# A change to a kernel

A Trainium2 kernel in Tile for eight cores. Each change is traced through the code before it is run; then its result is given, and at the end why.

## The inputs

From the reference program:

~~~python
D_MODEL = 1024
BATCH = 1
SEQ = 256
DEPTH = 1
RET_HEADS = 4
RET_QK_DIM = 64
RET_V_DIM = 128
RET_CHUNK = 128
RET_WIDTH = RET_HEADS * RET_V_DIM
MOBA_HEADS = 8
MOBA_HEAD_DIM = 64
MOBA_WIDTH = MOBA_HEADS * MOBA_HEAD_DIM
MOBA_BLOCK = 256
MOBA_TOPK = 3
MOBA_QBLOCK = 64
REL_BUCKETS = 32
REL_MAX_DIST = 128
D_FF = -(-8 * D_MODEL // (3 * 256)) * 256
MIX_WIDTH = RET_WIDTH + MOBA_WIDTH
IN_COLS = 2 * RET_HEADS * RET_QK_DIM + 2 * RET_WIDTH + 3 * MOBA_WIDTH
EPS = 1e-6
ROPE_BASE = 10000.0
kernel_name = "hybrid_retention_moba_sandwich_block"
_drawn_inputs = setup_float32
def setup_float32(seed: int = 0) -> dict:
    key = jax.random.key(0)
    ks = jax.random.split(key, 12)
    f32 = jnp.float32
    def w(k, shape, fan_in):
        return jax.random.normal(k, shape, f32) * fan_in ** -0.5
    def gain(k):
        return 1.0 + 0.02 * jax.random.normal(k, (DEPTH, D_MODEL), f32)
    return {
        "x": jax.random.normal(ks[0], (BATCH, SEQ, D_MODEL), f32),
        "w_in": w(ks[1], (DEPTH, D_MODEL, IN_COLS), D_MODEL),
        "w_out": w(ks[2], (DEPTH, MIX_WIDTH, D_MODEL), MIX_WIDTH),
        "pre_mix_norm": gain(ks[3]),
        "post_mix_norm": gain(ks[4]),
        "pre_ffn_norm": gain(ks[5]),
        "post_ffn_norm": gain(ks[6]),
        "rel_bias": 0.5 * jax.random.normal(ks[7], (REL_BUCKETS, MOBA_HEADS), f32),
        "w_gate": w(ks[8], (DEPTH, D_MODEL, D_FF), D_MODEL),
        "w_up": w(ks[9], (DEPTH, D_MODEL, D_FF), D_MODEL),
        "w_down": w(ks[10], (DEPTH, D_FF, D_MODEL), D_FF),
    }
def setup_float32(seed=0):
    import zlib
    import numpy as np
    out = dict(_drawn_inputs(seed))
    spreads = {}
    factors = {'post_mix_norm': 3.484, 'pre_ffn_norm': 3.235, 'post_ffn_norm': 4.753}
    for name, (base, spread) in spreads.items():
        noise = np.random.default_rng([zlib.crc32(name.encode()), seed]).standard_normal(out[name].shape)
        drawn = base * np.exp(spread * noise) if base else spread * noise
        out[name] = __import__('jax').numpy.asarray(drawn.astype(out[name].dtype))
    for name, factor in factors.items():
        out[name] = (out[name] * factor).astype(out[name].dtype)
    return out
def setup_inputs():
    return {k: jnp.asarray(v).astype(jnp.bfloat16) for k, v in setup_float32(0).items()}
~~~

## The kernel

This version passes the check below.

~~~python
import math
import numpy as np
import ml_dtypes
import concourse.bass as bass
from concourse import mybir
from concourse.libnrt import PhysicalAddress, get_dma_mask_from_physical, logical_to_physical_core_id
BF = mybir.dt.bfloat16
F32 = mybir.dt.float32
ACTF = mybir.ActivationFunctionType
ALU = mybir.AluOpType
AX = mybir.AxisListType
ENG = mybir.EngineType
EPS = 1e-6
def input_shard_spec():
    c8 = ("core_a", "core_b", "hbm")
    return {
        "w_gate": (None, None, c8),
        "w_up": (None, None, c8),
        "w_down": (None, c8, None),
    }
def _consts():
    bf = ml_dtypes.bfloat16
    p = np.arange(128)
    half = 32
    inv = 10000.0 ** (-np.arange(half, dtype=np.float64) / half)
    pos = np.arange(256, dtype=np.float64)
    ang = pos[None, :] * inv[:, None]
    c, s = np.cos(ang), np.sin(ang)
    cos = np.concatenate([c, c, c / 8, c / 8], 0)
    sin = np.concatenate([s, -s, s / 8, -s / 8], 0)
    lg = np.log1p(-np.exp(np.linspace(math.log(1 / 32), math.log(1 / 512), 4)))
    ret = np.zeros((4, 128, 512), np.float32)
    for h in range(4):
        dq = np.exp((pos - 128) * lg[h])
        d = np.concatenate([np.tile(dq, (64, 1)), np.tile(1.0 / dq, (64, 1))], 0)
        ret[h] = np.concatenate([cos * d, sin * d], 1)
    n = 255 - np.arange(384)
    nn = np.maximum(n, 0)
    nf = np.maximum(nn, 1).astype(np.float32)
    large = 16 + (np.log(nf / np.float32(16)) / np.float32(math.log(128 / 16)) * np.float32(16)).astype(np.int32)
    large = np.minimum(large, 31)
    buck = np.where(nn < 16, nn, large)
    hot = np.zeros((33, 384), np.float32)
    m = np.arange(384)
    hot[buck, m] = np.where(n >= 0, 1.0, 0.0)
    hot[32, m] = np.where(n >= 0, 0.0, -1e30)
    sel = np.zeros((4, 192), np.float32)
    sel[p // 32, p] = 1.0
    sel[p[0:64] % 4, 128 + p[0:64]] = 1.0
    return sel.astype(bf), ret.astype(bf), hot.astype(bf)
def kernel(tc, ins, outs):
    nc = tc.nc
    out = outs[0]
    names = ("sel", "ret", "hot")
    C = {k: nc.inline_tensor(a, "c_" + k) for k, a in zip(names, _consts())}
    x = ins["x"][0]
    w_in = ins["w_in"][0]
    w_out = ins["w_out"][0]
    with (
        tc.sbuf_pool(name="sb", bufs=1) as sb,
        tc.tile_pool(name="ps", bufs=1, space=bass.MemoryType.PSUM) as psp,
        tc.manual_schedule(engines={ENG.PE, ENG.Activation, ENG.DVE, ENG.SP}),
    ):
        def S(name, shape, dt=BF):
            return sb.tile(shape, dt, name=name, tag=name)
        def P(name, bank, shape, dt=F32):
            return psp.tile(shape, dt, name=name, tag=f"bank{bank}")
        x_sb = S("x_sb", [128, 2, 1024])
        win = S("win", [128, 8, 384])
        ident = S("ident", [128, 128])
        anti = S("anti", [128, 128])
        bsum = S("bsum", [128, 128], F32)
        esel = S("esel", [128, 4, 64])
        sel = S("sel", [4, 192])
        bs16 = S("bs16", [64, 64], F32)
        g2 = S("g2", [64, 256])
        g4 = S("g4", [4, 3, 256])
        rtab = S("rtab", [128, 512])
        swap = S("swap", [128, 128])
        mask = S("mask", [128, 128])
        hot = S("hot", [33, 384])
        rb = S("rb", [33, 8])
        g1r = S("g1r", [8, 128])
        wout = S("wout", [128, 8, 1024])
        wgu = S("wgu", [128, 8, 704])
        wd = S("wd", [128, 3, 1024])
        xs = S("xs", [128, 256])
        gn = S("gn", [128, 2, 256])
        eps = S("eps", [128, 1], F32)
        ones = S("ones", [128, 128])
        identf = S("identf", [128, 128], F32)
        junk = S("junk", [128, 512])
        def act(out, in_, f, **k):
            return nc.scalar.activation(out, in_, f, **k)
        def rsqrt(dst, src, n, tmp):
            act(tmp, src, ACTF.Ln, scale=1.0 / n, bias=eps[0:src.shape[0], :])
            act(dst, tmp, ACTF.Exp, scale=-0.5)
        mm = nc.tensor.matmul
        jp = P("jp", 7, [128, 512])
        def warm(n, cols=256):
            for _ in range(n):
                mm(jp[:, 0:cols], lhsT=junk[:, 0:128], rhs=junk[:, 0:cols], start=True, stop=True)
        nc.vector.memset(rb[:], 1.0)
        xv = x.rearrange("(t p) f -> p t f", p=128)
        wv = w_in.rearrange("(k p) c -> p k c", p=128)
        wo = w_out.rearrange("(r p) n -> p r n", p=128)
        nc.sync.dma_start(out=x_sb[:, 0, :], in_=xv[:, 0, :])
        nc.scalar.dma_start(out=g1r[:], in_=ins["pre_mix_norm"].rearrange("o (k p) -> (o k) p", p=128))
        nc.scalar.dma_start(out=x_sb[:, 1, :], in_=xv[:, 1, :])
        nc.gpsimd.dma_start(out=hot[:], in_=C["hot"][:, :])
        nc.scalar.dma_start(out=rb[0:32, :], in_=ins["rel_bias"][:, :])
        nc.scalar.preload_act_table_set("natural_log_exp_and_others")
        for dst, base, mult, step, cmpop in ((ident, 0, 1, -1, ALU.is_equal), (identf, 0, 1, -1, ALU.is_equal),
                                             (anti, -127, 1, 1, ALU.is_equal), (mask, 0, -1, 1, ALU.is_ge)):
            nc.gpsimd.memset(dst[:], 1.0)
            nc.gpsimd.affine_select(out=dst[:], in_=dst[:], compare_op=cmpop, fill=0.0, base=base,
                                    pattern=[[step, 128]], channel_multiplier=mult)
            if dst is identf:
                nc.gpsimd.dma_start(out=sel[:], in_=C["sel"][:, :])
                for i, nm in enumerate(("post_mix_norm", "pre_ffn_norm", "post_ffn_norm")):
                    nc.gpsimd.dma_start(out=g4[:, i, :], in_=ins[nm].rearrange("o (q f) -> (o q) f", q=4))
        def hit(view, base, pattern):
            nc.gpsimd.affine_select(out=view, in_=view, compare_op=ALU.not_equal, fill=fillv, base=base,
                                    pattern=pattern, channel_multiplier=1)
        nc.gpsimd.memset(bsum[:], 0.0)
        fillv = 1.0 / 1024
        for i in range(4):
            hit(bsum[:].rearrange("p (b c) -> p b c", b=4), -32 * i, [[0, 4], [-1, 32]])
        nc.gpsimd.memset(bs16[:], 1.0 / 1024)
        for base, mult, step in ((0, 1, -4), (3, -1, 4)):
            b4 = bs16[:].rearrange("p (a q) -> p a q", q=4)
            nc.gpsimd.affine_select(out=b4, in_=b4, compare_op=ALU.is_ge, fill=0.0, base=base,
                                    pattern=[[step, 16], [0, 4]], channel_multiplier=mult)
        nc.gpsimd.memset(esel[:], 0.0)
        fillv = 1.0
        for q in range(4):
            eq = esel[:, q, :].rearrange("p (a z) -> p z a", z=4)[:, q, :]
            for i in range(8):
                hit(eq, -16 * i, [[-1, 16]])
        nc.vector.memset(junk[:], 0.0)
        nc.vector.memset(eps[:], EPS)
        nc.vector.memset(ones[:], 1.0)
        warm(6)
        sw4 = swap[:].rearrange("p (b s c) -> p b s c", b=2, s=2)
        id4 = ident[:].rearrange("p (b s c) -> p b s c", b=2, s=2)
        for i in range(2):
            nc.vector.tensor_copy(sw4[:, :, i, :], id4[:, :, 1 - i, :])
        pid = nc.partition_id()
        j4 = pid % 4
        mixT = S("mixT", [128, 8, 32])
        mf = mixT[:].rearrange("p s f -> p (s f)")
        def own(arm):
            pick = S(f"pick{arm}", [128, 32])
            nc.vector.tensor_copy(pick[:], ident[:, bass.ds(j4 * 32, 32)])
            xsp = P(f"xsp{arm}", 2, [128, 256])
            def go():
                for q in range(4):
                    mm(xsp[32 * q:32 * q + 32, :], lhsT=pick[:], rhs=x_sb[:, arm, 256 * q:256 * q + 256],
                       start=True, stop=True)
                return lambda: nc.vector.tensor_copy(xs[:], xsp[:])
            return go
        def front(arm, mid=None, bve=None):
            def N(s):
                return f"{s}_{arm}"
            ss = S(N("ss"), [128, 2], F32)
            sq = S(N("sq"), [128, 1024])
            lr = S(N("lr"), [128, 2], F32)
            r1 = S(N("r1"), [128, 2], F32)
            warm(5)
            hT = S(N("hT"), [128, 8, 256])
            xt = [P(N(f"xt{i}"), (4, 5, 3, 6)[i], [128, 2, 256], BF) for i in range(4)]
            g1 = S(N("g1"), [128, 8], F32)
            def xT(t, ks):
                for k in ks:
                    nc.tensor.transpose(xt[k // 2][:, k % 2, t * 128:t * 128 + 128],
                                        x_sb[:, t, k * 128:k * 128 + 128], ident[:])
            xT(0, range(8))
            g1p = P(N("g1p"), 2, [128, 8], BF)
            nc.tensor.transpose(g1p[:], g1r[:], ident[0:8, 0:8])
            nc.vector.tensor_copy(g1[:], g1p[:])
            xT(1, range(4))
            if arm == 1:
                mid()
            xT(1, range(4, 8))
            for t in range(2):
                act(sq[:], x_sb[:, t, :], ACTF.Square, accum_out=ss[:, t:t + 1])
            if arm == 1:
                bve()
            for k in (0, 1, 2, 3, 4, 5, 7, 6):
                if k < 6 + arm:
                    nc.vector.tensor_scalar(hT[:, k, :], xt[k // 2][:, k % 2, :], g1[:, k:k + 1], None, ALU.mult)
                else:
                    act(hT[:, k, :], xt[k // 2][:, k % 2, :], ACTF.Copy, scale=g1[:, k:k + 1])
            rsqrt(r1[:], ss[:], 1024, lr[:])
            A = P(N("A"), 0, [128, 256])
            B = P(N("B"), 1, [128, 256])
            V = [P(N(f"V{t}"), 2 * (1 - t), [128, 128]) for t in range(2)] if arm == 0 else P(N("V"), 2, [128, 2, 128])
            rbp = P(N("rbp"), 3, [128, 256])
            rbc = S(N("rbc"), [128, 256], F32)
            oA, oB, oV = (0, 256, 128) if arm == 0 else (0, 128, 256)
            def pA(T, o, kk):
                for k in range(kk, kk + 4):
                    mm(T[:], lhsT=win[:, k, o:o + 128], rhs=hT[:, k, :], start=k == 0, stop=k == 7)
            def pV(kk):
                for k in range(kk, kk + 4):
                    for t in range(2):
                        mm(V[t][:] if arm == 0 else V[:, t, :], lhsT=hT[:, k, t * 128:t * 128 + 128],
                           rhs=win[:, k, oV:oV + 128], start=k == 0 and t * arm == 0, stop=k == 7 and (t == 1 or arm == 0))
            def pR():
                for t in range(2):
                    rt = r1[:, t:t + 1]
                    mm(rbp[:, t * 128:t * 128 + 128],
                       lhsT=bass.AP(tensor=rt.tensor, offset=rt.offset, ap=[rt.ap[0], [0, 128]]),
                       rhs=identf[:], start=True, stop=True)
                act(rbc[:], rbp[:], ACTF.Copy)
            v = S(N("v"), [128, 2, 128])
            def vevac():
                act(v[:, 0, :], V[0][:], ACTF.Copy, scale=r1[:, 0:1])
                nc.vector.tensor_scalar(v[:, 1, :], V[1][:], r1[:, 1:2], None, ALU.mult)
            pA(A, oA, 0)
            if arm == 0:
                pA(A, oA, 4)
                pR()
            else:
                pA(B, oB, 0)
                pA(A, oA, 4)
                pR()
                pA(B, oB, 4)
            return (A, B, V, rbc, v, vevac, r1, lambda: pA(B, oB, 0), lambda: pA(B, oB, 4),
                    lambda: pV(0), lambda: pV(4))
        with tc.If(pid < 4) as cmp:
            for o, c in ((0, 0), (64, 256)):
                nc.sync.dma_start(out=win[:, :, o:o + 64], in_=wv[:, :, bass.ds(j4 * 64 + c, 64)])
            nc.sync.dma_start(out=rtab[:], in_=C["ret"][bass.ds(j4, 1), :, :].rearrange("o p f -> (o p) f"))
            for o, c in ((256, 1024), (128, 512)):
                for kk in (0, 4):
                    nc.sync.dma_start(out=win[:, kk:kk + 4, o:o + 128],
                                      in_=wv[:, kk:kk + 4, bass.ds(j4 * 128 + c, 128)])
            A, B, V, rbc, v, vevac, r1, B0, B4, V0, V4 = front(0)
            ab = S("ab", [128, 2, 256])
            for i in range(2):
                nc.vector.tensor_tensor(ab[:, i, :], A[:], rtab[:, i * 256:i * 256 + 256], ALU.mult)
            B0()
            qk = [P(f"qk{i}", 4 + i, [64, 256]) for i in range(2)]
            for i in range(2):
                mm(qk[i][:], lhsT=ident[:, i * 64:i * 64 + 64], rhs=ab[:, 0, :], start=True, stop=False)
            for i in range(2):
                mm(qk[i][:], lhsT=swap[:, i * 64:i * 64 + 64], rhs=ab[:, 1, :], start=False, stop=True)
            B4()
            V0()
            qs = S("qs", [64, 256])
            ks = S("ks", [64, 256])
            nc.vector.tensor_tensor(qs[:], qk[0][:], rbc[0:64, :], ALU.mult)
            act(ks[:], qk[1][:], ACTF.Copy)
            gr = S("gr", [128, 256], F32)
            nc.vector.tensor_tensor(gr[:], B[:], rbc[:], ALU.mult)
            eg = S("eg", [128, 256], F32)
            grc = S("grc", [128, 256], F32)
            nc.vector.tensor_scalar(grc[:], gr[:], -40.0, None, ALU.max)
            std = P("std", 6, [128, 2, 128])
            sto = P("sto", 3, [128, 128])
            mm(std[:, 0, :], lhsT=ks[:, 0:128], rhs=qs[:, 0:128], start=True, stop=False)
            mm(std[:, 1, :], lhsT=ks[:, 128:256], rhs=qs[:, 128:256], start=False, stop=True)
            mm(sto[:], lhsT=ks[:, 0:128], rhs=qs[:, 128:256], start=True, stop=True)
            V4()
            sd = S("sd", [128, 2, 128])
            so = S("so", [128, 128])
            for t in range(2):
                nc.vector.scalar_tensor_tensor(sd[:, t, :], std[:, t, :], r1[:, t:t + 1], mask[:], ALU.mult, ALU.mult)
            act(so[:], sto[:], ACTF.Copy, scale=r1[:, 0:1])
            act(eg[:], grc[:], ACTF.Exp, scale=-1.0)
            vevac()
            act(eg[:], eg[:], ACTF.Ln, bias=1.0)
            orp = [P(f"orp{t}", 4 + t, [128, 128]) for t in range(2)]
            mm(orp[0][:], lhsT=v[:, 0, :], rhs=sd[:, 0, :], start=True, stop=True)
            mm(orp[1][:], lhsT=v[:, 0, :], rhs=so[:], start=True, stop=False)
            mm(orp[1][:], lhsT=v[:, 1, :], rhs=sd[:, 1, :], start=False, stop=True)
            osq = S("osq", [128, 2, 128])
            ssp = [P(f"ssp{t}", 1 + 2 * t, [128, 128]) for t in range(2)]
            og = S("og", [128, 256], F32)
            lro = S("lro", [128, 256], F32)
            rro = S("rro", [128, 256], F32)
            cols = [slice(128 * t, 128 * t + 128) for t in range(2)]
            gox = own(0)
            for t in range(2):
                act(osq[:, t, :], orp[t][:], ACTF.Square)
                mm(ssp[t][:], lhsT=ones[:], rhs=osq[:, t, :], start=True, stop=True)
                nc.vector.tensor_tensor(og[:, cols[t]], gr[:, cols[t]], orp[t][:], ALU.mult)
            gox = gox()
            warm(7)
            act(eg[:], eg[:], ACTF.Exp, scale=-1.0)
            for t in range(2):
                act(lro[:, cols[t]], ssp[t][:], ACTF.Ln, scale=1.0 / 128, bias=eps[:])
            nc.vector.tensor_tensor(og[:], og[:], eg[:], ALU.mult)
            for t in range(2):
                act(rro[:, cols[t]], lro[:, cols[t]], ACTF.Exp, scale=-0.5)
                nc.vector.tensor_tensor(mf[:, cols[t]], og[:, cols[t]], rro[:, cols[t]], ALU.mult)
            gox()
        with cmp.Else():
            for kk in (0, 4):
                for g in range(2):
                    nc.sync.dma_start(out=win[:, kk:kk + 4, 128 * g:128 * g + 128],
                                      in_=wv[:, kk:kk + 4, bass.ds(j4 * 128 + 1536 + 512 * g, 128)])
            def vload(kk):
                nc.sync.dma_start(out=win[:, kk:kk + 4, 256:384],
                                  in_=wv[:, kk:kk + 4, bass.ds(j4 * 128 + 2560, 128)])
            vload(0)
            vload(4)
            bias = S("bias", [128, 2, 256])
            bv = S("bv", [2, 384])
            bvp = P("bvp", 2, [2, 384])
            def mid():
                mm(bvp[:], lhsT=rb[:, bass.ds(j4 * 2, 2)], rhs=hot[:], start=True, stop=True)
            def bve():
                act(bv[:], bvp[:], ACTF.Copy)
                for h in range(2):
                    b = bv[h:h + 1, 0:256]
                    nc.sync.dma_start(out=bias[:, h, :], in_=bass.AP(
                        tensor=b.tensor, offset=b.offset, ap=[b.ap[0], [1, 128], [1, 256]]))
            A, B, V, rbc, v, vevac, r1, B0, B4, V0, V4 = front(1, mid, bve)
            V0()
            mq = S("mq", [128, 256])
            mk = S("mk", [128, 256])
            nc.vector.scalar_tensor_tensor(mq[:], A[:], 0.125, rbc[:], ALU.mult, ALU.mult)
            nc.vector.tensor_tensor(mk[:], B[:], rbc[:], ALU.mult)
            seg = [(h, t) for h in range(2) for t in range(2)]
            sc = [P(f"sc{i}", 3 + i, [128, 128 + 128 * t]) for i, (h, t) in enumerate(seg)]
            for i, (h, t) in enumerate(seg):
                mm(sc[i][:], lhsT=mq[64 * h:64 * h + 64, t * 128:t * 128 + 128],
                   rhs=mk[64 * h:64 * h + 64, 0:128 + 128 * t], start=True, stop=False)
            for i, (h, t) in enumerate(seg):
                mm(sc[i][:], lhsT=anti[:], rhs=bias[:, h, 128 - 128 * t:256], start=False, stop=True)
            V4()
            nmx = S("nmx", [128, 4], F32)
            sm = S("sm", [128, 4], F32)
            rs = S("rs", [128, 4], F32)
            pr = [S(f"pr{i}", [128, 128 + 128 * t]) for i, (h, t) in enumerate(seg)]
            pt = [S(f"pt{i}", [128, 128 + 128 * t]) for i, (h, t) in enumerate(seg)]
            ptp = [P(f"ptp{i}", (0, 1, 3, 4)[i], [128, 128 + 128 * t], BF) for i, (h, t) in enumerate(seg)]
            rsp = P("rsp", 5, [128, 256])
            rsb = S("rsb", [128, 256], F32)
            om = P("om", 6, [128, 256])
            for i in range(4):
                nc.vector.tensor_reduce(nmx[:, i:i + 1], sc[i][:], AX.X, ALU.max, negate=True)
                act(pr[i][:], sc[i][:], ACTF.Exp, bias=nmx[:, i:i + 1], accum_out=sm[:, i:i + 1])
            def trans(i):
                for o in range(0, 128 + 128 * (i % 2), 128):
                    nc.tensor.transpose(ptp[i][:, o:o + 128], pr[i][:, o:o + 128], ident[:])
            def omul(h):
                rows = slice(64 * h, 64 * h + 64)
                a, b = pt[2 * h], pt[2 * h + 1]
                mm(om[rows, 0:128], lhsT=v[:, 0, rows], rhs=a[:], start=True, stop=False)
                mm(om[rows, 128:256], lhsT=v[:, 0, rows], rhs=b[:, 0:128], start=False, stop=False)
                mm(om[rows, 128:256], lhsT=v[:, 1, rows], rhs=b[:, 128:256], start=False, stop=True)
            def ptc(i):
                nc.vector.tensor_copy(pt[i][:], ptp[i][:])
            for i in range(4):
                trans(i)
            ptc(0)
            for t in range(2):
                nc.vector.tensor_scalar(v[:, t, :], V[:, t, :], r1[:, t:t + 1], None, ALU.mult)
            ptc(1)
            ptc(2)
            nc.vector.reciprocal(rs[:], sm[:])
            ptc(3)
            omul(0)
            gox = own(1)
            for t in range(2):
                for h in range(2):
                    rt = rs[:, 2 * h + t:2 * h + t + 1]
                    mm(rsp[64 * h:64 * h + 64, t * 128:t * 128 + 128],
                       lhsT=bass.AP(tensor=rt.tensor, offset=rt.offset, ap=[rt.ap[0], [0, 64]]),
                       rhs=identf[:], start=True, stop=True)
            act(rsb[:], rsp[:], ACTF.Copy)
            omul(1)
            gox = gox()
            nc.vector.tensor_tensor(mf, om[:], rsb[:], ALU.mult)
            gox()
        def wo_load(a, b):
            nc.sync.dma_start(out=wout[:, a:b, :], in_=wo[:, a:b, :])
        wo_load(0, 2)
        wo_load(2, 4)
        wo_load(4, 6)
        wo_load(6, 8)
        wgv = ins["w_gate"][0].rearrange("(k two p) c -> two p k c", p=128, two=2)
        wuv = ins["w_up"][0].rearrange("(k two p) c -> two p k c", p=128, two=2)
        nc.vector.memset(wgu[0:1, :, 0:1], 0.0)
        nc.vector.memset(wgu[0:1, :, 384:385], 0.0)
        for h in range(2):
            nc.sync.dma_start(out=wgu[:, h::2, 0:352], in_=wgv[h])
            nc.sync.dma_start(out=wgu[:, h::2, 384:704], in_=wuv[h, :, :, 0:320])
        e1 = S("e1", [128, 8, 32])
        h2s = [S(f"h2s{h}", [128, 128]) for h in range(2)]
        E2 = ((0, 0, 1), (0, 1, 2), (0, 2, 4), (1, 0, 4))
        e2 = [S(f"e2_{i}", [128, 8, 32 * (b - a)]) for i, (h, a, b) in enumerate(E2)]
        E3 = ((0, 0, 96), (0, 96, 192), (0, 192, 256), (1, 0, 64), (1, 64, 128), (1, 128, 192), (1, 192, 256))
        fs = [S(f"fs{i}", [128, 4, b - a]) for i, (t, a, b) in enumerate(E3)]
        e3 = [S(f"e3_{i}", [128, 4, b - a]) for i, (t, a, b) in enumerate(E3)]
        fin = [S(f"fin{t}", [64, 256]) for t in range(2)]
        E4 = ((0, 0), (0, 1), (1, 0), (1, 1))
        e4 = [S(f"e4_{i}", [32, 8, 256]) for i in range(4)]
        for e in e4:
            nc.gpsimd.memset(e[:], 0.0)
        st = S("st", [128, 3, 4], F32)
        er = S("er", [128, 8, 32], F32)
        ng = 1 + len(E2) + len(E3) + len(E4) + 1
        with tc.collective(replica_groups=[list(range(8))],
                           shared_outs=[e1[:], er[:], *[e[:] for e in e2], *[e[:] for e in e3], *[e[:] for e in e4]], sems=ng) as cc:
            inc = cc.remote_dma_broadcast_einops(e1[:], mixT[:], remote_sem=cc.sems[0],
                                                 rearrange="R p S f -> S p R f")
            cc.wait_inc(cc.sems[0], inc, acquire=[e1[:]])
            gnp = P("gnp", 5, [128, 2, 256])
            g2p = P("g2p", 6, [64, 256])
            mm(gnp[:].rearrange("p a f -> p (a f)"), lhsT=sel[:, 0:128],
               rhs=g4[:, 0:2, :].rearrange("p a f -> p (a f)"), start=True, stop=True)
            mm(g2p[:], lhsT=sel[:, 128:192], rhs=g4[:, 2, :], start=True, stop=True)
            act(gn[:], gnp[:], ACTF.Copy)
            xsq = S("xsq", [128, 256])
            xsg = S("xsg", [128, 256])
            nc.vector.memset(st[:], 0.0)
            nc.vector.memset(st[:, 2, 0:1], 256 * EPS)
            act(xsq[:], xs[:], ACTF.Square, accum_out=st[:, 2, 3:4])
            act(g2[:], g2p[:], ACTF.Copy)
            nc.vector.tensor_tensor(xsg[:], xs[:], gn[:, 1, :], ALU.mult)
            nc.vector.tensor_scalar(st[:, 2, 3:4], st[:, 2, 3:4], 1.0 + 2.0 ** -14, 256 * EPS, ALU.mult, ALU.add)
            warm(4)
            mx = [P(f"mx{h}", 4 - h, [128, 128]) for h in range(2)]
            mg = [S(f"mg{h}", [128, 128], F32) for h in range(2)]
            j0 = [S(f"j0{h}", [128, 128]) for h in range(2)]
            j1 = [S(f"j1{h}", [128, 128]) for h in range(2)]
            j2 = [S(f"j2{h}", [128, 128]) for h in range(2)]
            for h in range(2):
                for r in range(8):
                    for q in range(4):
                        o = 256 * q + 128 * h
                        mm(mx[h][32 * q:32 * q + 32, :], lhsT=e1[:, r, :],
                           rhs=wout[:, r, o:o + 128], start=r == 0, stop=r == 7)
            sb4 = P("sb4", 5, [128, 4])
            def stat(h, j, i, dst, scale):
                nc.vector.tensor_tensor_reduce(out=dst[h][:], in0=mg[h][:], in1=i, scale=scale, scalar=0.0,
                                               op0=ALU.mult, op1=ALU.add, accum_out=st[:, h, j:j + 1])
            mgg = S("mgg", [128, 256])
            hc = [slice(128 * h, 128 * h + 128) for h in range(2)]
            sbd = P("sbd", 2, [128, 1])
            def gain(h):
                nc.vector.tensor_tensor(mg[h][:], mx[h][:], gn[:, 0, hc[h]], ALU.mult)
            gain(0)
            for h in range(2):
                act(j0[h][:], mx[h][:], ACTF.Square, accum_out=st[:, h, 0:1])
            for h in (2, 0, 1):
                mm(sbd[:], lhsT=bsum[:], rhs=st[:, h, 0:1], start=h == 2, stop=h == 1)
            stat(0, 1, xs[:, 0:128], j2, 2.0)
            act(j1[0][:], mg[0][:], ACTF.Square, accum_out=st[:, 0, 2:3])
            gain(1)
            for h in range(2):
                nc.vector.tensor_tensor(mgg[:, hc[h]], mg[h][:], gn[:, 1, hc[h]], ALU.mult)
            stat(1, 1, xs[:, 128:256], j2, 2.0)
            stat(1, 2, mg[1][:], j1, 1.0)
            ld = S("ld", [128, 1], F32)
            d = S("d", [128, 1], F32)
            rm = S("rm", [128, 1], F32)
            t1 = S("t1", [128, 1], F32)
            en = S("en", [128, 1], F32)
            lf = S("lf", [128, 1], F32)
            rf = S("rf", [128, 1], F32)
            rfs = S("rfs", [128, 32], F32)
            x1 = S("x1", [128, 257], F32)
            dd = S("dd", [128, 128])
            xT = [P(f"xT{h}", (6, 3)[h], [128, 128]) for h in range(2)]
            rfp = P("rfp", 5, [128, 32])
            u1 = S("u1", [128, 4], F32)
            act(ld[:], sbd[:], ACTF.Ln)
            act(d[:], ld[:], ACTF.Exp, scale=0.5)
            act(rm[:], ld[:], ACTF.Exp, scale=-0.5)
            nc.vector.tensor_scalar(dd[:], ident[:], d[:], None, ALU.mult)
            def sums(h):
                mm(sb4[:], lhsT=bsum[:], rhs=st[:, h, :], start=h == 2, stop=h == 1)
            sums(2)
            sums(0)
            for h in range(2):
                mm(xT[h][:], lhsT=mgg[:, hc[h]], rhs=ident[:], start=True, stop=False)
            warm(3)
            for h in range(2):
                mm(xT[h][:], lhsT=xsg[:, hc[h]], rhs=dd[:], start=False, stop=True)
            nc.vector.tensor_copy(h2s[0][:], xT[0][:])
            act(h2s[1][:], xT[1][:], ACTF.Copy)
            sums(1)
            nc.vector.tensor_copy(u1[:], sb4[:])
            nc.vector.scalar_tensor_tensor(t1[:], u1[:, 0:1], u1[:, 3:4], u1[:, 2:3], ALU.mult, ALU.add)
            nc.vector.scalar_tensor_tensor(en[:], u1[:, 1:2], d[:], t1[:], ALU.mult, ALU.add)
            act(lf[:], en[:], ACTF.Ln)
            act(rf[:], lf[:], ACTF.Exp, scale=-0.5)
            def rfpass():
                rt = rf[:, :]
                mm(rfp[:], lhsT=bass.AP(tensor=rt.tensor, offset=rt.offset, ap=[rt.ap[0], [0, 128]]),
                   rhs=identf[:, 0:32], start=True, stop=True)
            nc.vector.memset(wgu[0:1, 0, 352:353], 0.0)
            nc.sync.dma_start(out=wgu[:, :, 352:384],
                              in_=ins["w_up"][0].rearrange("(k p) c -> p k c", p=128)[:, :, 320:352])
            warm(5)
            for h in range(2):
                c = slice(128 * h, 128 * h + 128)
                nc.vector.scalar_tensor_tensor(x1[:, c], mg[h][:], rm[:], xs[:, c], ALU.mult, ALU.add)
            for i, (h, a, b) in enumerate(E2):
                inc = cc.remote_dma_broadcast_einops(e2[i][:], h2s[h][:, 32 * a:32 * b], remote_sem=cc.sems[1 + i],
                                                     repeat="R p f -> S p R f")
                cc.wait_inc(cc.sems[1 + i], inc, acquire=[e2[i][:]])
            warm(2)
            ffs = ((0, 128), (128, 128), (256, 96))
            gu = [[P(f"gu{i}{f}", f * 2 + i, [128, 256]) for f in range(2)] for i in range(2)]
            gx = P("gx", 4, [128, 384])
            def ffn(p, q, f, ii=(0, 1)):
                h, a, b = E2[p]
                k = 2 * q + h
                rhs = e2[p][:, :, 32 * (q - a):32 * (q - a) + 32]
                for i in ii:
                    if f < 2:
                        mm(gu[i][f][:], lhsT=wgu[:, k, 384 * i + 128 * f:384 * i + 128 * f + 128], rhs=rhs, start=k == 0, stop=k == 7)
                    elif f == 2:
                        mm(gx[64 * i:64 * i + 64, 0:256], lhsT=wgu[:, k, 384 * i + 256:384 * i + 320], rhs=rhs, start=k == 0, stop=False)
                    else:
                        mm(gx[64 * i:64 * i + 64, 256:384], lhsT=wgu[:, k, 320:384],
                           rhs=rhs[:, 4 * i:4 * i + 4, :], start=False, stop=k == 7)
            for p in range(3):
                for q in range(*E2[p][1:]):
                    ffn(p, q, 0)
                if p == 1:
                    rfpass()
                    nc.vector.tensor_copy(rfs[:], rfp[:])
                    nc.vector.tensor_scalar(x1[:, 256:257], en[:], EPS, None, ALU.mult)
                    nc.vector.memset(wd[0:1, :, 0:1], 0.0)
                    inc = cc.remote_dma_broadcast_einops(er[:], rfs[:], remote_sem=cc.sems[ng - 1], repeat="R p f -> S p R f")
                    cc.wait_inc(cc.sems[ng - 1], inc, acquire=[er[:]])
            x1h = S("x1h", [64, 2, 257], F32)
            nc.sync.dma_start(out=wd[:, 0:2, :],
                              in_=ins["w_down"][0, 0:256, :].rearrange("(k p) c -> p k c", p=128))
            nc.sync.dma_start(out=wd[0:96, 2, :], in_=ins["w_down"][0, 256:352, :])
            for t in range(2):
                for q in range(4):
                    o = 32 * q + 16 * t
                    nc.sync.dma_start(out=x1h[:].rearrange("(a q) t f -> q a t f", q=4)[q, :, t, :], in_=x1[o:o + 16, :])
            for f in (2, 3):
                for p in range(4):
                    for q in range(*E2[p][1:]):
                        ffn(p, q, f)
            for q in range(4):
                ffn(3, q, 0)
            aT = [S(f"aT{f}", [128, 2, 8, 16]) for f in range(3)]
            def glu(dst, g, u, n):
                nc.vector.tensor_tensor(dst.rearrange("p t s a -> p s t a"),
                                        g.rearrange("p (s t a) -> p s t a", s=n, t=2),
                                        u.rearrange("p (s t a) -> p s t a", s=n, t=2), ALU.mult)
            rx = S("rx", [96, 384], F32)
            erf = er[:].rearrange("p r a -> p (r a)")
            nc.vector.tensor_copy(rx[:, 0:256], erf[0:96, :])
            nc.vector.tensor_copy(rx[0:64, 256:384], erf[0:64, 0:128])
            nc.vector.tensor_copy(rx[64:96, 256:384], erf[64:96, 128:256])
            gs = [S(f"gs{f}", [128, 256], F32) for f in range(2)] + [S("gs2", [96, 384], F32)]
            sg = [S(f"sg{f}", [128, 256], F32) for f in range(2)] + [S("sg2", [96, 384], F32)]
            def gate(f):
                g, r = (gu[0][f][:], erf) if f < 2 else (gx[0:96, :], rx[:])
                nc.vector.tensor_tensor(gs[f][:], g, r, ALU.mult)
                act(sg[f][:], gs[f][:], ACTF.Silu)
            for i in range(2):
                for p in range(4):
                    for q in range(*E2[p][1:]):
                        ffn(p, q, 1, (i,))
            gate(2)
            gate(0)
            glu(aT[2][0:64], sg[2][0:64, 0:256], gx[64:128, 0:256], 8)
            for u in range(2):
                glu(aT[2][64:96, :, 4 * u:4 * u + 4, :], sg[2][64 * u:64 * u + 32, 256:384],
                    gx[32 + 64 * u:64 + 64 * u, 256:384], 4)
            glu(aT[0][:], sg[0][:], gu[1][0][:], 8)
            gate(1)
            glu(aT[1][:], sg[1][:], gu[1][1][:], 8)
            nc.scalar.preload_act_table_set("natural_log_exp_and_others")
            fp = [P(f"fp{i}", (6, 5, 4, 0, 1, 2, 3)[i], [128, 4, b - a]) for i, (t, a, b) in enumerate(E3)]
            def dn(i, f):
                t, a, b = E3[i]
                m = ffs[f][1]
                mm(fp[i][:], lhsT=aT[f][0:m, t].rearrange("p s a -> p (s a)"),
                   rhs=wd[0:m, f, :].rearrange("p (q s) -> p q s", q=4)[:, :, a:b], start=f == 0, stop=f == 1)
            def e3send(i):
                sm3 = cc.sems[1 + len(E2) + i]
                inc = cc.remote_dma_broadcast_einops(e3[i][:], fs[i][:], remote_sem=sm3,
                                                     rearrange="R (S a) q f -> S (R a) q f", sizes={"a": 16})
                cc.wait_inc(sm3, inc, acquire=[e3[i][:]])
            for i, f in ((0, 0), (1, 0), (2, 0), (0, 2), (1, 2), (2, 2), (0, 1), (1, 1), (2, 1)):
                dn(i, f)
            for i in range(7):
                if i > 2:
                    for f in (0, 2, 1):
                        dn(i, f)
                if i in (1, 4, 6):
                    act(fs[i][:], fp[i][:], ACTF.Copy)
                else:
                    nc.vector.tensor_copy(fs[i][:], fp[i][:])
                e3send(i)
            FO = ((0, 0, 256, (0, 1, 2)), (1, 0, 128, (3, 4)), (1, 128, 256, (5, 6)))
            fo = [P(f"fo{k}", (7, 6, 5)[k], [64, b - a]) for k, (t, a, b, ii) in enumerate(FO)]
            fg = S("fg", [64, 2, 256], F32)
            so4 = S("so4", [64, 8], F32)
            lo = S("lo", [64, 2], F32)
            ro = S("ro", [64, 2], F32)
            fb = [P(f"fb{t}", 4 * (1 - t), [64, 1]) for t in range(2)]
            def fsum(k):
                t, a, b, ii = FO[k]
                for i in ii:
                    c, d = E3[i][1:]
                    for q in range(4):
                        mm(fo[k][:, c - a:d - a], lhsT=esel[:, q, :], rhs=e3[i][:, q, :],
                           start=q == 0 and i == ii[0], stop=q == 3 and i == ii[-1])
                j3 = S(f"j3{k}", [64, b - a])
                act(j3[:], fo[k][:], ACTF.Square, accum_out=so4[:, k:k + 1])
                nc.vector.tensor_tensor(fg[:, t, a:b], fo[k][:], g2[:, a:b], ALU.mult)
            def fbs(t, kk):
                for k in kk:
                    mm(fb[t][:], lhsT=bs16[:], rhs=so4[:, k:k + 1], start=k == kk[0], stop=k == kk[-1])
            def root(t, exp):
                if exp:
                    act(ro[:, t:t + 1], lo[:, t:t + 1], ACTF.Exp, scale=-0.5)
                else:
                    act(lo[:, t:t + 1], fb[t][:], ACTF.Ln, bias=x1h[:, t, 256:257])
            def final(t):
                nc.vector.scalar_tensor_tensor(fin[t][:], fg[:, t, :], ro[:, t:t + 1], x1h[:, t, 0:256], ALU.mult, ALU.add)
            fsum(0)
            fsum(1)
            fbs(0, (0,))
            root(0, False)
            root(0, True)
            final(0)
            fsum(2)
            fbs(1, (1, 2))
            root(1, False)
            root(1, True)
            final(1)
            for arm in tc.SwitchCoreId([ENG.Pool]):
                rank = arm.logical % 8
                phys = [logical_to_physical_core_id(arm.logical - rank + r, arm.node_id_4, trn_type="TRN2")
                        for r in range(8)]
                pa = PhysicalAddress.from_phys(phys[0], node_id=arm.node_id_4)
                for i, (t, v) in enumerate(E4):
                    cc.remote_dma(e4[i][:, rank, :], fin[t][32 * v:32 * v + 32, :], remote_sem=cc.sems[ng - 5 + i],
                                  pid=pa.pnc, routing_id=pa.rid,
                                  dma_engine_mask=get_dma_mask_from_physical(phys[rank], phys[0]))
                if rank == 0:
                    inc = sum(bin(get_dma_mask_from_physical(p, phys[0])).count("1") for p in phys)
                    for i in range(4):
                        cc.wait_inc(cc.sems[ng - 5 + i], inc, acquire=[e4[i][:]])
        for i, (t, v) in enumerate(E4):
            (nc.scalar if (t, v) == (0, 1) else nc.sync).dma_start(out=out[0].rearrange("(r t v a) (q f) -> t v (a q) r f", r=8, t=2, v=2, q=4)[t, v],
                              in_=e4[i][:])
~~~

## The check

Each version is built for the chip and then run in the instruction-level simulator with its race detector on. The run must end, and the outputs must be finite and agree with the reference within bounds. A version can fail by a data race, a semaphore race, a deadlock, NaN or inf, wrong values, a read of memory that it has not written, or a refusal by the build. The simulator fills memory that was never written with NaN and refuses most reads of bytes that still belong to an earlier tile. Tile gives a tile its slot at its first write; tiles of one tag take their slots in the order in which the code first writes them, while other ready work may be reordered; a deadlock over slots is found when the kernel is built.

## Change 1, to the kernel above

~~~diff
--- before.py
+++ after.py
@@ -140,6 +140,9 @@
         nc.vector.memset(junk[:], 0.0)
         nc.vector.memset(eps[:], EPS)
         nc.vector.memset(ones[:], 1.0)
+        e4 = [S(f"e4_{t}", [64, 8, 256]) for t in range(2)]
+        for t in range(2):
+            nc.vector.memset(e4[t][:], 0.0)
         warm(6)
         sw4 = swap[:].rearrange("p (b s c) -> p b s c", b=2, s=2)
         id4 = ident[:].rearrange("p (b s c) -> p b s c", b=2, s=2)
@@ -397,13 +400,9 @@
         fs = [S(f"fs{i}", [128, 4, b - a]) for i, (t, a, b) in enumerate(E3)]
         e3 = [S(f"e3_{i}", [128, 4, b - a]) for i, (t, a, b) in enumerate(E3)]
         fin = [S(f"fin{t}", [64, 256]) for t in range(2)]
-        E4 = ((0, 0), (0, 1), (1, 0), (1, 1))
-        e4 = [S(f"e4_{i}", [32, 8, 256]) for i in range(4)]
-        for e in e4:
-            nc.gpsimd.memset(e[:], 0.0)
         st = S("st", [128, 3, 4], F32)
         er = S("er", [128, 8, 32], F32)
-        ng = 1 + len(E2) + len(E3) + len(E4) + 1
+        ng = 1 + len(E2) + len(E3) + 2 + 1
         with tc.collective(replica_groups=[list(range(8))],
                            shared_outs=[e1[:], er[:], *[e[:] for e in e2], *[e[:] for e in e3], *[e[:] for e in e4]], sems=ng) as cc:
             inc = cc.remote_dma_broadcast_einops(e1[:], mixT[:], remote_sem=cc.sems[0],
@@ -640,14 +639,16 @@
                 phys = [logical_to_physical_core_id(arm.logical - rank + r, arm.node_id_4, trn_type="TRN2")
                         for r in range(8)]
                 pa = PhysicalAddress.from_phys(phys[0], node_id=arm.node_id_4)
-                for i, (t, v) in enumerate(E4):
-                    cc.remote_dma(e4[i][:, rank, :], fin[t][32 * v:32 * v + 32, :], remote_sem=cc.sems[ng - 5 + i],
+                for t in range(2):
+                    cc.remote_dma(e4[t][:, rank, :], fin[t][:], remote_sem=cc.sems[ng - 3 + t],
                                   pid=pa.pnc, routing_id=pa.rid,
                                   dma_engine_mask=get_dma_mask_from_physical(phys[rank], phys[0]))
                 if rank == 0:
                     inc = sum(bin(get_dma_mask_from_physical(p, phys[0])).count("1") for p in phys)
-                    for i in range(4):
-                        cc.wait_inc(cc.sems[ng - 5 + i], inc, acquire=[e4[i][:]])
-        for i, (t, v) in enumerate(E4):
-            (nc.scalar if (t, v) == (0, 1) else nc.sync).dma_start(out=out[0].rearrange("(r t v a) (q f) -> t v (a q) r f", r=8, t=2, v=2, q=4)[t, v],
-                              in_=e4[i][:])
+                    for t in range(2):
+                        cc.wait_inc(cc.sems[ng - 3 + t], inc, acquire=[e4[t][:]])
+        for t in range(2):
+            for v in range(2):
+                (nc.sync, nc.scalar)[v].dma_start(
+                    out=out[0].rearrange("(r t v a) (q f) -> t v (a q) r f", r=8, t=2, v=2, q=4)[t, v],
+                    in_=e4[t][32 * v:32 * v + 32])
~~~

### Trace

**Step 1. The hunks.**
- Hunk 1: after the `ones` memset, two SBUF tiles `e4_0` and `e4_1`, each `[64, 8, 256]` bf16, are made and zeroed by VectorE, before `warm(6)`.
- Hunk 2: the list `E4`, four `[32, 8, 256]` tiles and their GpSimd memsets go; `ng` becomes `1 + len(E2) + len(E3) + 2 + 1`.
- Hunk 3: two `cc.remote_dma` calls per core replace four; semaphore index `ng - 3 + t`; two waits on rank 0.
- Hunk 3, its end: the output stores become a double loop over `t`, `v`, reading `e4[t][32 * v:32 * v + 32]`, on SP for v=0 and ACT for v=1.

**Step 2. Names and operands of the new memsets.** `S` is defined before hunk 1 and takes `name`, `shape`, with dt BF by default. The list is bound in `kernel`'s own scope and not inside an arm of `tc.If`, so `*[e[:] for e in e4]` in `shared_outs` sees two tiles. Is any other use of `E4` left? The old uses were in `ng`, the remote loop and the store loop; all three are replaced. The loop variable `t` leaks, but later code binds it again in each loop, and `front` and `own` bind their own. The memset writes SBUF from partition 0 over 64 partitions, 2048 elements each, with constant 0.0: legal for VectorE.

**Step 3. Space.** Old: four tiles at 8 × 256 × 2 = 4096 bytes per partition, 16384 in all, because the allocator reserves bytes on all partitions even for a 32-row tile. New: two tiles, 8192. The requirement falls by 8 KiB. Each tag is its own name with `bufs=1`, so no later tile waits for the slot of `e4_0`. Nothing to add up further.

**Step 4. Semaphore indices.** `len(E2)` is 4 and `len(E3)` is 7, so `ng` = 1 + 4 + 7 + 2 + 1 = 15, indices 0 to 14. The e1 send uses 0. The E2 sends use `1 + i`: 1, 2, 3, 4. `e3send` uses `1 + len(E2) + i`: 5 for i=0, 8 for i=3, 11 for i=6. The last hop uses `ng - 3 + t`: 12 and 13. The `er` send uses `ng - 1` = 14. All 15 are used once; nothing aliases. The senders and the wait on rank 0 use the same expression.

**Step 5. Is the awaited count still right?** Each of the eight ranks issues one DMA per t on semaphore 12 + t, with mask `get_dma_mask_from_physical(phys[rank], phys[0])`. Rank 0 waits for the sum of the popcounts of those masks over all p, itself included. Before, each semaphore also got one DMA per rank, for a single (t, v). So there is still one contribution per rank per semaphore. Could the doubled partition count change the contribution? The expression depends on the mask alone, not on the shape; 64 rows contain every factor of two that 32 rows did. The inside of `cc.remote_dma` is not printed, so how it splits rows over the mask is an unseen detail. No smaller increment meets the wait: the count is the full total of all contributors.

**Step 6. Shapes and coverage of the remote write.** Source `fin[t][:]` is `[64, 256]` bf16; destination `e4[t][:, rank, :]` is `[64, 256]` bf16. Rank 0 writes bytes 0 to 511 of each row, rank 3 bytes 1536 to 2047, rank 7 bytes 3584 to 4095. The eight writes are disjoint. `final(t)` writes all 64 rows and 256 columns of `fin[t]` in one instruction, so the whole source is written before a send that depends on it. The old halves were rows 0–31 and 32–63 of the same tile, so their union equals the new transfer.

**Step 7. Can a remote write meet the zeroing?** The memset has moved from GpSimd to VectorE, while peers write rank 0's `e4`. Suspicion: does anything on rank 0 order the VectorE memset before a peer's write? The tile is listed in `shared_outs`, and the collective has ready signals that its peers wait for; a tile in that list brings its earlier accessor, now VectorE, into the dependency. The exact emission is not printed. A second path exists in the data: a peer sends only after `final(t)`, which needs `fsum`, which reads `e3`, which waits for contributions from every rank, rank 0 included. Rank 0's `fs[0]` copy is a VectorE instruction far behind the memset in that queue, which is strict FIFO. The Trainium skill warns that VectorE order alone does not make a same-engine read after write safe, so queue position by itself is no completion proof. The tracked `shared_outs` dependency closes the case.

**Step 8. Neighbours on VectorE.** Before the added memsets stands `memset(ones[:], 1.0)`, after them the copies into `swap` that wait for GpSimd's `ident`. The memsets have no input and are the first writes of tiles that share their tags with no other, so here they wait for no earlier access and form no cycle. `warm(6)` reads `junk`, whose memset is earlier in the queue. The removed GpSimd memsets had no other consumer than the collective and the stores.

**Step 9. The stores.** `out[0]` has 256 rows, r t v a = 8·2·2·8. Index `[t, v]` leaves `(a q) r f` = [32, 8, 256]. Row of `fin[t]` is 4·a' + q with a' from 0 to 15, as `x1h`'s `(a q)` view says; v = a' // 8 gives rows 32v to 32v+31. First trip (0,0): rows 0–31. Middle (0,1): rows 32–63. Last (1,1): rows 32–63 of `e4[1]`. Source and destination shapes agree. One-index slicing of a multi-dim tile already appears as `aT[2][0:64]`.

**Step 10. Order of stores against arrivals.** On rank 0, `acquire=[e4[t][:]]` covers the whole tile, so both halves v=0 and v=1 are behind the wait for semaphore 12 + t. ACT now issues two stores, (0,1) and (1,1), after its last `root(1, True)`. Could a wait on ACT block something needed for arrival? The sends need `fin[1]`, whose last ACT input, the Exp into `ro`, stands earlier in the ACT order; the stores follow the collective block. No cycle. On ranks 1 to 7 nothing waits, and the stores read the zeros from the memset, which are finite and written over all 64 rows.

**Step 11. Weighing.** The indices, counts, shapes and row mapping all close by arithmetic. The riskiest new access is the VectorE zeroing of rank 0's `e4`, against the peers' writes; `shared_outs=[..., *[e[:] for e in e4]]` closes it, backed by the data dependency through `e3`. The remaining doubt is the unseen splitting in `cc.remote_dma` for 64 rows. The forecast is that the version passes.

Verdict before the run: it passes the check (chance of passing: 88 in 100).

### Result

The version passed the check.

## Why change 1 passed

A near version read memory that it had not written, or went out of bounds:

~~~text
concourse.bass_interp.WorkerFailure: Worker process crashed during simulation: 2 (exit code 1), 3 (exit code 1), 4 (exit code 1), 5 (exit code 1), 6 (exit code 1), 7 (exit code 1)
Worker 2 raised RuntimeError: Attempt to read data for sbuf tensor e4_0_655 (id: 101) accessed memory that's uninitialized
(The other workers' errors are in this exception's `raised`, and on stderr.)
~~~

From that version to this one:

~~~diff
--- before.py
+++ after.py
@@ -141,4 +141,7 @@
         nc.vector.memset(eps[:], EPS)
         nc.vector.memset(ones[:], 1.0)
+        e4 = [S(f"e4_{t}", [64, 8, 256]) for t in range(2)]
+        for t in range(2):
+            nc.vector.memset(e4[t][:], 0.0)
         warm(6)
         sw4 = swap[:].rearrange("p (b s c) -> p b s c", b=2, s=2)
@@ -398,9 +401,7 @@
         e3 = [S(f"e3_{i}", [128, 4, b - a]) for i, (t, a, b) in enumerate(E3)]
         fin = [S(f"fin{t}", [64, 256]) for t in range(2)]
-        E4 = ((0, 0), (0, 1), (1, 0), (1, 1))
-        e4 = [S(f"e4_{i}", [32, 8, 256]) for i in range(4)]
         st = S("st", [128, 3, 4], F32)
         er = S("er", [128, 8, 32], F32)
-        ng = 1 + len(E2) + len(E3) + len(E4) + 1
+        ng = 1 + len(E2) + len(E3) + 2 + 1
         with tc.collective(replica_groups=[list(range(8))],
                            shared_outs=[e1[:], er[:], *[e[:] for e in e2], *[e[:] for e in e3], *[e[:] for e in e4]], sems=ng) as cc:
@@ -639,13 +640,15 @@
                         for r in range(8)]
                 pa = PhysicalAddress.from_phys(phys[0], node_id=arm.node_id_4)
-                for i, (t, v) in enumerate(E4):
-                    cc.remote_dma(e4[i][:, rank, :], fin[t][32 * v:32 * v + 32, :], remote_sem=cc.sems[ng - 5 + i],
+                for t in range(2):
+                    cc.remote_dma(e4[t][:, rank, :], fin[t][:], remote_sem=cc.sems[ng - 3 + t],
                                   pid=pa.pnc, routing_id=pa.rid,
                                   dma_engine_mask=get_dma_mask_from_physical(phys[rank], phys[0]))
                 if rank == 0:
                     inc = sum(bin(get_dma_mask_from_physical(p, phys[0])).count("1") for p in phys)
-                    for i in range(4):
-                        cc.wait_inc(cc.sems[ng - 5 + i], inc, acquire=[e4[i][:]])
-        for i, (t, v) in enumerate(E4):
-            (nc.scalar if (t, v) == (0, 1) else nc.sync).dma_start(out=out[0].rearrange("(r t v a) (q f) -> t v (a q) r f", r=8, t=2, v=2, q=4)[t, v],
-                              in_=e4[i][:])
+                    for t in range(2):
+                        cc.wait_inc(cc.sems[ng - 3 + t], inc, acquire=[e4[t][:]])
+        for t in range(2):
+            for v in range(2):
+                (nc.sync, nc.scalar)[v].dma_start(
+                    out=out[0].rearrange("(r t v a) (q f) -> t v (a q) r f", r=8, t=2, v=2, q=4)[t, v],
+                    in_=e4[t][32 * v:32 * v + 32])
~~~

On ranks 1 to 7 nothing ever arrives in `e4`: the remote writes go to `phys[0]`, and `cc.wait_inc` for these buffers stands under `if rank == 0`. Yet every core runs the stores of `e4[t][32 * v:32 * v + 32]`. Those bytes must therefore have been written locally, and the added `nc.vector.memset(e4[t][:], 0.0)` does that for all 64 rows and all 8 × 256 columns of both tiles.

The near version has no memset of `e4`, neither the old GpSimd one nor the new one. Its message names `e4_0_655` as uninitialized, raised by worker 2, with workers 2 to 7 crashed. That fits the stores on cores that receive nothing; worker 8 is missing from the list, and why is not shown. The deciding rule comes from the check: a store's read of sbuf memory that was never written is refused.

On rank 0 the stores wait because `acquire=[e4[t][:]]` makes its later reads wait for the full count. The count still fits: eight ranks each send one transfer per `t` on `cc.sems[ng - 3 + t]`, indices 12 and 13 of 15, clear of 0 to 11 and of 14.

On a chip. No chip run of this version is shown, and a pass in the simulator leaves that open.

The trace in hindsight. The forecast was right. Step 10 decided it: ranks 1 to 7 "read the zeros from the memset", which the near version's crash confirms as the needed write. Two passages are false. Step 2 says that `own` binds its own `t`, but `own` uses no `t` at all; its conclusion that the leaked variable is harmless stands. Step 10 says "On ranks 1 to 7 nothing waits". The settled fact on arms is that a dependent after the join waits for the largest count over the arms, with the join padding the others, so the stores there wait for the padded total. The conclusion about zeros stands. Step 7 rested on the unprinted emission of `shared_outs`, step 5 on the unprinted inside of `cc.remote_dma`; the pass settles both for the simulator only. Step 11 ranked the ordering above initialisation, though the near version failed by initialisation.

To carry over. When receive buffers filled on one core only are merged or their zeroing is moved, check that every core which later reads them and receives nothing still writes all their bytes locally first, and that count and semaphore index still match the senders.
